# A change to a kernel

A Trainium2 kernel in raw Bass. Each change is traced through the code before it is run; then its result is given, and at the end why.

## The inputs

From the reference program:

~~~python
D_MODEL = 1024
BATCH = 1
SEQ = 512
DEPTH = 1
SB_HEADS = 8
SB_HEAD_DIM = 64
SB_WIDTH = SB_HEADS * SB_HEAD_DIM
SB_BLOCK = 128
GDN_HEADS = 4
GDN_HEAD_DIM = 128
GDN_WIDTH = GDN_HEADS * GDN_HEAD_DIM
GDN_CONV = 4
GDN_CHUNK = 64
D_MIX = SB_WIDTH + GDN_WIDTH
D_IN = 3 * SB_WIDTH + 4 * GDN_WIDTH + 2 * GDN_HEADS
PEER_HEADS = 8
PEER_NKEYS = 128
PEER_EXPERTS = PEER_NKEYS * PEER_NKEYS
PEER_DKEY = 256
PEER_HALF = PEER_DKEY // 2
PEER_TOPK = 16
PEER_TOKEN_BLOCK = 128
EPS = 1e-6
kernel_name = 'hybrid_stickbreak_gdn_peer'
_drawn_inputs = setup_inputs
def setup_inputs(seed: int = 0) -> dict:
    key = jax.random.key(seed)
    ks = jax.random.split(key, 17)
    f32 = jnp.float32
    L = DEPTH
    def nrm(k, shape, scale):
        return jax.random.normal(k, shape, f32) * scale
    def gain(k, shape):
        return 1.0 + 0.02 * jax.random.normal(k, shape, f32)
    dt = jnp.exp(jax.random.uniform(ks[8], (L, GDN_HEADS), f32, math.log(1e-3), math.log(1e-1)))
    return {
        'x': jax.random.normal(ks[0], (BATCH, SEQ, D_MODEL), f32),
        'norm1_g': gain(ks[1], (L, D_MODEL)),
        'w_in': nrm(ks[2], (L, D_MODEL, D_IN), D_MODEL ** -0.5),
        'sb_q_norm_g': gain(ks[3], (L, SB_HEAD_DIM)),
        'sb_k_norm_g': gain(ks[4], (L, SB_HEAD_DIM)),
        'sb_out_norm_g': gain(ks[5], (L, SB_HEAD_DIM)),
        'gdn_conv_w': nrm(ks[6], (L, GDN_CONV, 3 * GDN_WIDTH), GDN_CONV ** -0.5),
        'gdn_a_log': jnp.log(jax.random.uniform(ks[7], (L, GDN_HEADS), f32, 1.0, 16.0)),
        'gdn_dt_bias': dt + jnp.log(-jnp.expm1(-dt)),
        'gdn_out_norm_g': gain(ks[9], (L, GDN_HEAD_DIM)),
        'w_out': nrm(ks[10], (L, D_MIX, D_MODEL), D_MIX ** -0.5),
        'norm2_g': gain(ks[11], (L, D_MODEL)),
        'peer_w_q': nrm(ks[12], (L, D_MODEL, PEER_HEADS * PEER_DKEY), D_MODEL ** -0.5),
        'peer_keys1': nrm(ks[13], (L, PEER_HEADS, PEER_NKEYS, PEER_HALF), PEER_HALF ** -0.5),
        'peer_keys2': nrm(ks[14], (L, PEER_HEADS, PEER_NKEYS, PEER_HALF), PEER_HALF ** -0.5),
        'peer_u': nrm(ks[15], (L, PEER_EXPERTS, D_MODEL), D_MODEL ** -0.5),
        'peer_v': nrm(ks[16], (L, PEER_EXPERTS, D_MODEL), PEER_TOPK ** -0.5),
    }
def setup_inputs(seed=0):
    import zlib
    import numpy as np
    out = dict(_drawn_inputs(seed))
    spreads = {}
    factors = {'sb_q_norm_g': 5.552,
     'sb_k_norm_g': 6.448,
     'sb_out_norm_g': 3.399,
     'gdn_out_norm_g': 15.256,
     'norm2_g': 13.034}
    for name, (base, spread) in spreads.items():
        noise = np.random.default_rng([zlib.crc32(name.encode()), seed]).standard_normal(out[name].shape)
        drawn = base * np.exp(spread * noise) if base else spread * noise
        out[name] = __import__('jax').numpy.asarray(drawn.astype(out[name].dtype))
    for name, factor in factors.items():
        out[name] = (out[name] * factor).astype(out[name].dtype)
    return out
~~~

## The kernel

This version passes the check below. Parts that the changes do not touch are left out, as marked.

~~~python
import math
from contextlib import ExitStack
import concourse.bass as bass
from concourse import mybir
ALU = mybir.AluOpType
ACT = mybir.ActivationFunctionType
AX = mybir.AxisListType
F32 = mybir.dt.float32
I32 = mybir.dt.int32
U32 = mybir.dt.uint32
P = 128
D = 1024
T = 512
NT = T // P
DC = D // P
SBH, SBD = 8, 64
SBW = SBH * SBD
GH, GD = 4, 128
GW = GH * GD
CONV = 4
EPS = 1e-6
COL_GQ, COL_Z = 3 * SBW, 3 * SBW + 3 * GW
COL_AB = COL_Z + GW
PH, NKEYS, HALF, TOPK = 8, 128, 128, 16
KEY_BITS = 7
NS = 2 * PH
SEL = PH * TOPK
NEG = -1.0e30
LOWEST = -3.0e38
NL = 7
KB = 256
GT = 2
NG = NT // GT
TG = GT * P
BLOCK_COL = {"gq": COL_GQ, "gk": COL_GQ + GW, "gv": COL_GQ + 2 * GW, "z": COL_Z,
             "sq": 0, "sk": SBW, "sv": 2 * SBW}
CHANNELS = ("gq", "gk", "gv")
BLOCKS = [["gk", "gq", "gv", "z", "sk", "sq", "sv"], ["sk", "sq", "sv", "gk", "gq", "gv", "z"]]
WCOLS = 256
NBLK = 2 * len(BLOCKS[0])
NUNIT = 2 * NBLK
WRING = [3, 2]
AT_ONCE = [4, 2, 1, 1]
def step_heads(t, i):
    n = AT_ONCE[t]
    return [i % 2 + 2 * (hh + n * (i // 2)) for hh in range(n)]
UH = 2
UK = UH * TOPK
NQ = P // UK
LAG = UK + 4
UNITS = NT * PH // UH
ZG, ZW = 36, 32
CHOOSE_AT, CHOOSE_EVERY = SEL - 20, 14
LINKS = 13
def link_places():
    at = {}
    first = {(i, h): (i - 1) * SEL + CHOOSE_AT + CHOOSE_EVERY * h for i in range(1, NT) for h in range(PH)}
    first.update({(0, h): 24 + CHOOSE_EVERY * (h - 3) for h in range(3, PH)})
    first[0, 2] = 9
    for choice, n in first.items():
        for link in range(LINKS):
            at.setdefault(n + link, []).append(choice + (link,))
    for link in range(LINKS):
        at.setdefault(1 + link // 2, []).append((0, 1, link))
    return at
LINK_AT = link_places()
CHOICES = [(0, 0)] + sorted({choice[:2] for links in LINK_AT.values() for choice in links})
SOFT_BEFORE = 8
WEIGH_BEFORE, WEIGH_AFTER = [UK - 4, UK - 3, UK - 2], [1, 2, 3]
SOFT = {UK * (k + 1) - SOFT_BEFORE: k for k in range(UNITS)}
def spread(main, extra):
    out, j = [], 0
    for i, m in enumerate(main):
        out.append(m)
        want = len(extra) * (i + 1) // len(main)
        out += extra[j:want]
        j = want
    return out
def unit(g, u):
    b, k = divmod(u, 2)
    return BLOCKS[g][b // 2], b % 2, k
def unit_of(g, name, part, k):
    return 4 * BLOCKS[g].index(name) + 2 * part + k
def inverse(t):
    return [("bc", t, 0), ("kk", t, 0)] + [(kind, t, lv) for lv in range(NL) for kind in ("x", "y")]
def recur(t):
    return [("nw", t, 0), ("vn", t, 0), ("os", t, 0), ("st", t, 0), ("on", t, 0)]
def stick(tiles, ahead):
    steps = [(t, i) for t in tiles for i in range(SBH // AT_ONCE[t])]
    out = []
    for k in range(len(steps) + ahead + 1):
        for kind, behind in (("z", 0), ("r", ahead), ("o", ahead + 1), ("sp", 1)):
            if 0 <= k - behind < len(steps):
                out.append((kind,) + steps[k - behind])
    return out
STICKS = [step[1:] for tiles in ([0, 1], [2, 3]) for step in stick(tiles, 2) if step[0] == "z"]
def route(t):
    return [("h2T", t, 0), ("h2T", t, 1), ("q", t, 0), ("q", t, 1), ("s", t, 0), ("q", t, 2), ("s", t, 1),
            ("q", t, 3), ("s", t, 2), ("s", t, 3)]
def first_group():
    after = {0: [("ga", 0, 0)], 1: [("silu", 0, 0), ("ga", 0, 1)], 4: [("silu", 0, 3), ("sqr", 0, 0)],
             5: [("ss", 0, 0), ("silu", 0, 4), ("ga", 0, 2)], 8: [("silu", 0, 7), ("sqr", 0, 1)],
             9: [("ss", 0, 1), ("silu", 0, 8)],
             10: [("silu", 0, 9), ("qk", 0, 0), ("qk", 1, 0)], 13: [("mv", 0, 0)], 14: [("mv", 1, 0), ("mk", 0, 0)],
             15: [("mk", 1, 0)], 18: [("sn", 0, 1)], 19: [("sn", 1, 1)], 20: [("sback", 0, 1)],
             21: [("sback", 1, 1)], 22: [("sn", 0, 0)], 23: [("sn", 1, 0)], 24: [("sback", 0, 0)], 25: [("sback", 1, 0)]}
# ... lines 107 to 125 left out
HELD = {("st", 1, 0): 1, ("add", 1, 0): 8, ("add", 1, 1): 8, ("n2", 1, 0): 8}
LAST_QUERIES = {26: ("q", 0, 3), 27: ("s", 0, 3), 28: ("q", 1, 2), 29: ("s", 1, 2), 30: ("q", 1, 3), 31: ("s", 1, 3)}
# ... lines 128 to 144 left out
SCALE_AT, BEGIN = 32, 40
DELTA = 143
LEVELS = DELTA + 8
RECUR = LEVELS + 4 * NL
MIXED = RECUR + 20
END = MIXED + 14
# ... lines 151 to 206 left out
def layer_kernel(nc, x, norm1_g, w_in, w_ab, sb_q_norm_g, sb_k_norm_g, sb_out_norm_g, gdn_conv_w, gdn_a_log,
                 gdn_dt_bias, gdn_out_norm_g, w_out, norm2_g, peer_w_q, keys_t, peer_u, peer_v, out):
    x_d = x[0].rearrange("(t p) d -> p t d", p=P)
    out_d = out[0].rearrange("(t p) d -> p t d", p=P)
# ... lines 211 to 213 left out
    BEFORE, AT = first_group(), places()
    ORDER = BEFORE + [step for n in sorted(AT) for step in AT[n]]
# ... lines 216 to 222 left out
    BEFORE_USES = {b: max(n for step, (bb, n) in USE.items() if bb == b) for b in (4, 5, 6, 7)}
    UNITS_DONE = [step for step in ORDER if step[0] == "proj" and unit(step[1], step[2])[0] in CHANNELS]
    NORMED = [step for step in ORDER if step[0] == "sn"]
    with ExitStack() as ctx:
        def sb(name, shape, dt=F32):
            return ctx.enter_context(nc.sbuf_tensor(name, shape, dt))
        def sem(name):
            return ctx.enter_context(nc.semaphore(name))
        arena = sb("arena", [P, 211 * KB])
        def at(kb, *shape):
            n = math.prod(shape)
            o = int(kb * KB)
            v = arena[:, o:o + n]
            if len(shape) == 2:
                v = v.rearrange("p (a b) -> p a b", a=shape[0])
            elif len(shape) == 3:
                v = v.rearrange("p (a b c) -> p a b c", a=shape[0], b=shape[1])
            return v
        xs = at(0, NT, D)
        S = at(189, GH, P)
# ... lines 243 to 245 left out
        swap = at(202.5, P)
# ... lines 247 to 271 left out
        def of_tiles(i0, i1, i2, i3):
            return [at(k, GH, P) for k in (i0, i1, i2, i3)]
# ... lines 274 to 285 left out
        UB, VB = 8, 10
        TAIL = NT * SEL - UK
        v_row = [at(16 + 4 * i if i < 8 else 203 + 4 * (i - 8), D) for i in range(VB)]
        u_row = [at(48 + 4 * i, D) for i in range(UB)]
        FIRST = 8
        first_row = [at(k, D) for k in (122, 126, 174, 80, 84, 170, 178, 182)]
        EARLY, EARLY_AT = 8, 29
        zrows = [at(80, UK * ZG), at(84.5, UK * ZG)]
# ... lines 294 to 327 left out
        psum = ctx.enter_context(nc.psum_tensor("psum", [P, 8, 512], F32))
        bank = [psum[:, i] for i in range(8)]
# ... lines 330 to 338 left out
        s = {n: sem(n) for n in (
# ... lines 340 to 343 left out
            "h2_rdy", "h2p_rdy", "e_out", "u_free", "v_free",
            "linked", "weighed", "gel_rdy", "z_clear", "y_half", "y_out", "last_out", "stored")}
        def filled(kind, t, i=0, slot=0):
            b, n = USE[kind, t, i, slot]
            return bank_full[b], n
        def read(kind, t, i=0, slot=0):
            b, n = USE[kind, t, i, slot]
            return bank_read[b], n
        def bank_for(kind, t, i=0, slot=0):
            return bank[USE[kind, t, i, slot][0]]
        def heads(v):
            return v.rearrange("p (h i) -> p h i", h=GH)
        def half_of(v, lv, second):
            return v.rearrange("p (n two z) -> p n two z", two=2, z=1 << lv)[:, :, second]
        def halves_of(v, lv, second):
            return v.rearrange("p h (n two z) -> p (h n) two z", two=2, z=1 << lv)[:, :, second]
        def linked(t, h, link):
            return s["linked"], CHOICES.index((t, h)) * LINKS + link + 1
        def of(g):
            return slice(g * GT, (g + 1) * GT)
        def u_place(n):
            if n < FIRST:
                return first_row[n], first_in[n], 1
            return u_row[n % UB], u_in[n % UB], (n - FIRST) // UB + 1
        def v_place(n):
            m = n - TAIL
            if m < 0:
                return v_row[n % VB], v_in[n % VB], n // VB + 1, n - VB + 1
            s_, turn_ = m % (VB + UB), m // (VB + UB)
            if s_ < UB:
                return u_row[s_], tail_in[s_], turn_ + 1, n - VB - UB + 1 if turn_ else 0
            return v_row[s_ - UB], v_in[s_ - UB], TAIL // VB + turn_ + 1, n - VB - UB + 1
        def unit_rows(j):
            group, place = j % NQ, j // NQ
            return group, place, group * (UK // NQ) + place
        pars = [(cwc[:], gdn_conv_w),
                (abc[:, 0:GH], gdn_a_log[0].partition_broadcast(P)),
                (abc[:, GH:2 * GH], gdn_dt_bias[0].partition_broadcast(P)),
                (ggc[:], gdn_out_norm_g[0].rearrange("(p o) -> p o", o=1))]
        for k, g in enumerate((sb_q_norm_g, sb_k_norm_g, sb_out_norm_g)):
            for half in range(2):
                pars.append((sgc[half * SBD:(half + 1) * SBD, k:k + 1], g[0].rearrange("(p o) -> p o", o=1)))
        block = ctx.enter_context(nc.Block())
        @block.sync
        def _(sp):
            def w_block(g, b):
                block_ = BLOCK_COL[BLOCKS[g][b // 2]] // WCOLS + b % 2
                slot = b % WRING[g]
                if b >= WRING[g]:
                    sp.wait_ge(*filled("proj", g, 2 * (b - WRING[g]) + 1))
                sp.dma_start(wbuf[g][slot], w_in[block_]).then_inc(w_block_in[g][slot], 16)
            for t in range(GT):
                sp.dma_start(xs[:, t], x_d[:, t]).then_inc(x_in[t], 16)
            w_block(0, 0)
            sp.dma_start(g1c[:], norm1_g).then_inc(s["g1_in"], 16)
# ... lines 399 to 403 left out
            for t in range(GT, NT):
                sp.dma_start(xs[:, t], x_d[:, t]).then_inc(x_in[t], 16)
            for c in range(5, DC):
                sp.dma_start(w_out_s[0][c], w_out_d[:, c]).then_inc(s["wout_in"], 16)
# ... lines 408 to 414 left out
            sp.wait_ge(*filled("sback", 1, 0))
            for half in range(2):
                for c in range(DC):
                    sp.dma_start(w_q_h[half][c], w_q_d[:, c, half * NS // 2 * HALF:(half + 1) * NS // 2 * HALF]).then_inc(s["wq_in"], 16)
            sp.dma_start(keysT, keys_t[0].rearrange("a d n -> d a n")).then_inc(s["keys_in"], 16)
            sp.wait_ge(*filled("os", 0))
# ... lines 421 to 425 left out
            sp.dma_start(w_out_s[1][2], w_out_d[:, 2]).then_inc(s["wout_in"], 16)
            for t in range(GT, NT):
                sp.wait_ge(*filled("y", t, NL - 1))
                sp.wait_ge(*read("qk", t))
            for c in (3, 4):
                sp.dma_start(w_out_s[1][c], w_out_d[:, c]).then_inc(s["wout_in"], 16)
            sp.wait_ge(*filled("mk", 3))
            sp.wait_ge(*filled("mv", 3))
            for c in range(5, DC):
                sp.dma_start(w_out_s[1][c], w_out_d[:, c]).then_inc(s["wout_in"], 16)
            sp.wait_ge(*filled("os", 3))
            for c in (0, 1):
                sp.dma_start(w_out_s[1][c], w_out_d[:, c]).then_inc(s["wout_in"], 16)
            sp.wait_ge(*read("st", 3))
            sp.wait_ge(s["on_rdy"], NT)
            for c in (0, 1, 2, 6):
                sp.dma_start(w_q_s[c], w_q_d[:, c]).then_inc(s["wq_in"], 16)
            sp.wait_ge(*filled("mix", 3, 1))
            sp.dma_start(keysT, keys_t[0].rearrange("a d n -> d a n")).then_inc(s["keys_in"], 16)
            sp.wait_ge(*filled("wo", 3, 1))
            for c in (3, 4, 5, 7):
                sp.dma_start(w_q_s[c], w_q_d[:, c]).then_inc(s["wq_in"], 16)
            for i in range(NT):
                for half in range(2 if i < NT - 1 else 1):
                    cols = slice(half * 512, (half + 1) * 512)
                    sp.wait_ge(s["y_out"], 2 * i + half + 1)
                    for q in range(NQ):
                        sp.dma_start(out_d[q * UK:(q + 1) * UK, i, cols], xs[q::NQ, i, cols]).then_inc(s["stored"], 16)
            sp.wait_ge(s["stored"], 16 * 2 * NQ * NT)
        @block.gpsimd
        def _(pool):
            pool.memset(ones[:], 1.0)
            pool.drain()
            def tri(dst, src, op, base, cm, step, fill):
                return pool.affine_select(out=dst, in_=src, compare_op=op, fill=fill, base=base,
                                          pattern=[[step, P]], channel_multiplier=cm)
            tri(ident[:], ones[:], ALU.is_equal, 0, 1, -1, 0.0).then_inc(s["ident_rdy"], 1)
            pool.memset(nones, -1.0)
            pool.memset(sb_mask, 0.0)
            pool.memset(causal_add[:], 0.0)
            pool.memset(lv_mask, 1.0)
            pool.memset(halo, 0.0)
            pool.drain()
            tri(ntri_ge[:], nones, ALU.is_ge, 0, 1, -1, 0.0)
            tri(tri_gt[:], ones[:], ALU.is_gt, 0, 1, -1, 0.0)
            tri(tri_le[:], ones[:], ALU.is_ge, 0, -1, 1, 0.0)
            tri(causal_add[:], causal_add[:], ALU.is_ge, 0, -1, 1, NEG)
            tri(sb_mask, sb_mask, ALU.is_gt, 0, -1, 1, NEG)
            pool.affine_select(out=quarter, in_=ones[:, 0:NQ], compare_op=ALU.is_ge, fill=0.0, base=0,
                               pattern=[[-UK, NQ]], channel_multiplier=1)
            for lv in range(NL):
                z = 1 << lv
                n = P // (2 * z)
                m = lv_mask[:, lv].rearrange("p (b h z) -> p b h z", b=n, h=2)
                pool.memset(m[:, :, 1], 0.0)
                pool.drain()
# ... lines 482 to 486 left out
            pool.affine_select(out=quarter, in_=quarter, compare_op=ALU.is_ge, fill=0.0, base=UK - 1,
                               pattern=[[UK, NQ]], channel_multiplier=-1)
            pool.tensor_copy(swap.rearrange("p (r q) -> p r q", q=NQ), ident[:].rearrange("p (q r) -> p r q", q=NQ))
            pool.iota(iota[:], pattern=[[NKEYS, TOPK]], base=0, channel_multiplier=0,
                      allow_small_or_imprecise_dtypes=True)
            pool.drain()
            pool.engine_nop().then_inc(s["consts"], 1)
            def gather_u(i, c):
                n = i * SEL + c
                if c % TOPK == 0:
                    pool.wait_ge(*linked(i, c // TOPK, 11))
# ... lines 498 to 503 left out
                elif n == 6:
                    for half in range(2):
                        pool.wait_ge(*filled("mix", 1, half))
                elif FIRST <= n < FIRST + UB - 1:
                    pool.wait_ge(s["wo_part"], n - FIRST + 1)
                elif n == FIRST + UB - 1:
                    pool.wait_ge(*filled("wo", 1, 1))
                if n >= FIRST + UB:
                    pool.wait_ge(s["u_free"], n - UB + 1)
                row, landed, _ = u_place(n)
                pool.indirect_dma_start(row, None, u_d, bass.IndirectOffsetOnAxis(ap=eid[i % 2][:, c:c + 1], axis=0)
                                        ).then_inc(landed, 16)
            def gather_v(k, j):
                n = k * UK + j
                at_ = unit_rows(j)[2]
                if j == 0:
                    pool.wait_ge(*linked(k * UH // PH, k * UH % PH + UH - 1, 12))
                row, landed, _, free = v_place(n)
                if free > 0:
                    pool.wait_ge(s["v_free"], free)
                if TAIL <= n < TAIL + UB:
                    pool.wait_ge(s["u_free"], NT * SEL - UB + n - TAIL + 1)
                pool.indirect_dma_start(row, None, v_d,
                                        bass.IndirectOffsetOnAxis(ap=eidT[k % (2 * PH // UH)][:, at_:at_ + 1], axis=0)
                                        ).then_inc(landed, 16)
            for n in range(NT * SEL + LAG):
                if n < NT * SEL:
                    gather_u(*divmod(n, SEL))
                if n == UK // 2:
                    pool.memset(zrows[0], 0.0)
                    pool.memset(zrows[1], 0.0).then_inc(s["z_clear"], 1)
                if n == EARLY_AT:
                    pool.wait_ge(*filled("q", 1, 1))
# ... lines 537 to 541 left out
        def _(pe):
            def claim(kind, t, i=0, slot=0):
                b, n = USE[kind, t, i, slot]
                if n > 1:
                    pe.wait_ge(bank_read[b], n - 1)
                return bank[b]
            def project(g, u):
                name, part, k = unit(g, u)
# ... lines 550 to 562 left out
            def gate_steps(g, i):
                if i == 0:
                    ps = claim("ga", g, 0)
                    pe.wait_ge(s["wab_in"], 16)
                    for dc in range(DC):
                        pe.wait_ge(*read("ht", g, dc))
                    for k in range(GT):
                        for dc in range(DC):
                            mm = pe.matmul(ps[:, k * 2 * GH:(k + 1) * 2 * GH], hT[g][:, dc, k * P:(k + 1) * P], wab[:, dc],
                                           start=dc == 0, stop=dc == DC - 1)
                    mm.then_inc(filled("ga", g, 0)[0], 1)
                elif i == 2:
                    ps = claim("ga", g, 2)
                    pe.wait_ge(s["consts"], 1)
                    pe.wait_ge(s["gate_dve"], 3 * g + 2)
                    gall = g_[:, of(g)].rearrange("p t h -> p (t h)")
                    n = GT * GH
                    pe.matmul(ps[:, 0:n], tri_le[:], gall, start=True, stop=True)
                    pe.matmul(ps[:, n:2 * n], tri_gt[:], gall, start=True, stop=True)
                    pe.matmul(ps[:, 2 * n:3 * n], ones[:], gall, start=True, stop=True).then_inc(filled("ga", g, 2)[0], 1)
            def attention(kind, t, i):
                n, w = STICKS.index((t, i)), AT_ONCE[t] * P
# ... lines 585 to 623 left out
            def delta(kind, t, i):
# ... lines 625 to 701 left out
                elif kind == "os":
# ... lines 703 to 705 left out
                    for h in range(GH):
                        pe.matmul(a[:, cols[h]], qdT[t][:, h], S[:, h], start=True, stop=False)
                        mm = pe.matmul(a[:, cols[h]], attnT[t][:, h], nv[t][:, h], start=False, stop=True)
                    mm.then_inc(filled("os", t)[0], 1)
                elif kind == "st":
                    b = claim("st", t)
                    pe.wait_ge(*read("vn", t))
                    for h in range(GH):
                        mm = pe.matmul(b[:, cols[h]], kd[t][:, h], nv[t][:, h], start=True, stop=True)
                    mm.then_inc(filled("st", t)[0], 1)
            def step_(kind, t, i):
                if kind == "ht":
                    ps = claim("ht", t, i)
                    pe.wait_ge(s["diag_rdy"], t + 1)
                    for k in range(GT):
                        mm = pe.matmul(ps[:, k * P:(k + 1) * P], xs[:, GT * t + k, i * P:(i + 1) * P], diag[t][:, k], start=True, stop=True)
                    mm.then_inc(filled("ht", t, i)[0], 1)
                elif kind == "proj":
# ... lines 724 to 726 left out
                elif kind == "ss":
                    ps = claim("ss", t, i)
                    pe.wait_ge(s["gsq_rdy"], 2 * t + i + 1)
                    for k in range(GT):
                        for h in range(GH):
                            mm = pe.matmul(ps[:, k * GH + h:k * GH + h + 1], gsq[t][:, h, k * P:(k + 1) * P], ones[:, 0:1],
                                           start=True, stop=True)
                    mm.then_inc(filled("ss", t, i)[0], 1)
                elif kind == "sback":
# ... lines 736 to 743 left out
                elif kind == "mix":
# ... lines 745 to 752 left out
                    mm.then_inc(filled("mix", t, i)[0], 1)
                elif kind == "wo" and t == 1:
                    if i == 0:
                        both = [claim("wo", 1, half) for half in range(2)]
                        for a in range(2):
                            pe.wait_ge(*read("mix", 1, a))
                        for c in range(DC):
                            for half in range(2):
                                mm = pe.matmul(both[half], mixT[1][:, c], w_out_s[0][c][:, half * 512:(half + 1) * 512],
                                               start=c == 0, stop=c == DC - 1)
                                if c == DC - 1 and half == 0:
                                    mm.then_inc(filled("wo", 1, 0)[0], 1)
                            if c < DC - 1:
# ... lines 766 to 782 left out
                elif kind == "q":
# ... lines 784 to 786 left out
                            pe.wait_ge(*read("h2T", t, a))
                    if i % 2 == 0:
                        pe.wait_ge(s["wq_in"], 16 * DC * (3 if t >= GT else 1 + i // 2))
                    for j in range(4 * i, 4 * i + 4):
                        for c in range(DC):
                            w = w_q_s[c] if t >= GT else w_q_h[i // 2][c]
                            at_ = j if t >= GT else j % (NS // 2)
                            mm = pe.matmul(ps[:, j % 4 * P:(j % 4 + 1) * P], w[:, at_ * HALF:(at_ + 1) * HALF], h2T[t][:, c],
                                           start=c == 0, stop=c == DC - 1)
                    mm.then_inc(filled("q", t, i)[0], 1)
                elif kind == "s":
                    ps = claim("s", t, i)
                    pe.wait_ge(*read("q", t, i))
                    pe.wait_ge(s["keys_in"], 16 * (t // GT + 1))
                    for j in range(4 * i, 4 * i + 4):
                        mm = pe.matmul(ps[:, j % 4 * NKEYS:(j % 4 + 1) * NKEYS], qs[t % 2][:, j], keysT[:, j], start=True, stop=True)
                    mm.then_inc(filled("s", t, i)[0], 1)
                elif kind in ("bc", "kk", "qk", "x", "y", "mk", "mv", "nw", "vn", "os", "st"):
                    delta(kind, t, i)
            def load_y(i):
                if i:
                    pe.wait_ge(s["y_out"], 2 * i)
                else:
                    for b in (6, 7):
                        pe.wait_ge(bank_read[b], BEFORE_USES[b])
                for half in range(2):
                    pe.wait_ge(*read("wo", i, half))
                    pe.matmul(bank[6 + half], swap, xs[:, i, half * 512:(half + 1) * 512], start=True,
                              stop=False, skip_group_check=True)
            def rows(k, j):
                if j == 0:
                    pe.wait_ge(s["weighed"], 6 * (k + 1))
                last = k % (SEL // UK) == SEL // UK - 1 and j + NQ == UK
                order = [(half, jj) for half in range(2) for jj in range(j, j + NQ)]
                if k * UK + j + NQ == NT * SEL:
                    order = [(half, jj) for jj in range(j, j + NQ) for half in range(2)]
                for half, jj in order:
                    n = k * UK + jj
                    group, place, at_ = unit_rows(jj)
                    z0 = at_ * ZG - place * (ZG - ZW)
                    row, landed, times, _ = v_place(n)
                    if half == 0:
                        pe.wait_ge(landed, 16 * times)
                    mm = pe.matmul(bank[6 + half][group * UK:(group + 1) * UK],
                                   zrows[k % 2][:, z0:z0 + ZW],
                                   row[:, half * 512:(half + 1) * 512],
                                   start=False, stop=last, skip_group_check=True)
                    if half:
                        mm.then_inc(s["v_free"], 1)
                    elif last and jj == j + NQ - 1:
                        mm.then_inc(s["y_half"], 1)
            pe.wait_ge(s["ident_rdy"], 1)
            for step in BEFORE:
                step_(*step)
            for n in range(NT * SEL + LAG):
                i, c = divmod(n - LAG - 2, SEL)
                if c == 0 and 0 <= i < NT:
                    load_y(i)
                for step in AT.get(n, []):
                    step_(*step)
                k, j = divmod(n - LAG, UK)
                if k >= 0 and j % NQ == NQ - 1:
                    rows(k, j - NQ + 1)
        @block.scalar
        def _(act):
            def gate_steps(g, i):
                tiles = of(g)
                if i == 1:
                    act.wait_ge(s["par_in"], 16 * len(pars))
                    act.preload_act_table_set("natural_log_exp_and_others")
                    if g == 0:
                        act.activation(ea, abc[:, 0:GH], ACT.Exp)
                    act.wait_ge(s["gate_dve"], 3 * g + 1)
                    act.activation(gt2[:, tiles], gt2[:, tiles], ACT.Exp)
                    act.activation(gt3[:, tiles], ab[:, tiles, GH:], ACT.Exp, scale=-1.0)
                    act.drain()
                    act.activation(gt2[:, tiles], gt2[:, tiles], ACT.Ln, bias=1.0).then_inc(s["gate_act"], 1)
                elif i == 2:
                    act.wait_ge(*filled("ga", g, 2))
                    act.preload_act_table_set("natural_log_exp_and_others")
                    sums = bank_for("ga", g, 2)[:, 0:3 * GT * GH].rearrange("p (a t h) -> p a t h", a=3, t=GT)
                    act.mul(ngc[:, tiles], sums[:, 0], -1.0)
                    act.activation(egc[:, tiles], sums[:, 0], ACT.Exp)
                    act.activation(ekd[:, tiles], sums[:, 1], ACT.Exp)
                    act.activation(etot[:, tiles], sums[:, 2], ACT.Exp).then_inc(read("ga", g, 2)[0], 1)
                    act.wait_ge(s["rs_rdy"], 2 * g + 1)
                    act.activation(lnrs[:, tiles], rs_k[:, tiles], ACT.Ln).then_inc(s["gate_act"], 1)
            def projected(g, u):
                name, part, k = unit(g, u)
                ps = bank_for("proj", g, u)[:, 0:TG]
# ... lines 877 to 888 left out
            def silu(g, u):
                name, part, k = unit(g, u)
                n = UNITS_DONE.index(("proj", g, u))
                act.wait_ge(s["conv_done"], n + 1)
                dst = {"gk": gkT, "gq": gqT, "gv": gvT}[name][g][:, 2 * part + k]
                act.activation(dst, conv[g][n % 2], ACT.Silu).then_inc(s["silu_done"], 1)
            def attention(kind, t, i):
                n, g = STICKS.index((t, i)), t // GT
                width = (t + 1) * AT_ONCE[t] * P
                if kind == "z":
# ... lines 899 to 901 left out
                    act.wait_ge(*filled("z", t, i))
                    if n >= 2 and g == 0:
                        act.wait_ge(s["r_ps"], n - 1)
                    elif n >= 2:
# ... lines 906 to 921 left out
            def step_(kind, t, i):
                g = t // GT
                if kind == "xsq":
# ... lines 925 to 928 left out
                    for k in range(0 if t else 1, GT):
                        n = GT * t + k
                        act.wait_ge(x_in[n], 16)
                        ins = act.activation(junk[t][k], xs[:, n], ACT.Square, accum_out=xss[:, n:n + 1])
                    ins.then_inc(s["xss_rdy"], 1)
                elif kind == "ht":
                    if t == 0 and i == 0:
                        act.wait_ge(s["g1_in"], 16)
                    act.wait_ge(*filled("ht", t, i))
# ... lines 938 to 1001 left out
                elif kind == "mix":
                    act.wait_ge(*filled("mix", t, i))
                    if t == 3 and i == 0:
                        act.wait_ge(*filled("wo", 2, 1))
                    gain = ggc[:] if i else sgc[:, 2:3]
                    act.activation(mixT[t][:, 4 * i:4 * i + 4], heads(bank_for("mix", t, i)), ACT.Copy, scale=gain
                                   ).then_inc(read("mix", t, i)[0], 1)
                elif kind == "h2T":
                    act.wait_ge(*filled("h2T", t, i))
                    if t == 1 and i == 0:
                        act.wait_ge(s["u_free"], FIRST)
                    elif t and i == 0:
                        act.wait_ge(*filled("q", t - 1, 3))
                    act.copy(h2T[t][:, 4 * i:4 * i + 4], heads(bank_for("h2T", t, i))).then_inc(read("h2T", t, i)[0], 1)
                elif kind == "q":
                    act.wait_ge(*filled("q", t, i))
                    if t >= 2:
                        act.wait_ge(*linked(t - 2, PH - 1, 3))
                    elif t == 1 and i == 0:
                        act.wait_ge(s["u_free"], 2)
                    act.copy(qs[t % 2][:, 4 * i:4 * i + 4], heads(bank_for("q", t, i))).then_inc(read("q", t, i)[0], 1)
                elif kind == "s":
                    act.wait_ge(*filled("s", t, i))
                    act.copy(qs[t % 2][:, 4 * i:4 * i + 4], heads(bank_for("s", t, i))).then_inc(read("s", t, i)[0], 1)
                    if t == 0 and i == 0:
                        load_h2(0)
            def soft(k):
                v = gates[k * UK // SEL % 2][:, k * UK % SEL:k * UK % SEL + UK]
                act.wait_ge(*linked(k * UH // PH, k * UH % PH + UH - 1, 7))
                act.activation(v, v, ACT.Exp).then_inc(s["e_out"], 1)
            def finish(i):
                for half in range(2):
                    if half:
                        act.wait_ge(s["v_free"], SEL * (i + 1))
                    else:
                        act.wait_ge(s["y_half"], i + 1)
                    act.copy(xs[:, i, half * 512:(half + 1) * 512], bank[6 + half]).then_inc(s["y_out"], 1)
            def load_h2(i):
                act.wait_ge(s["h2_rdy"], i + 1)
                if i:
                    act.wait_ge(s["u_free"], i * SEL)
                else:
                    for b in (4, 5):
                        act.wait_ge(bank_read[b], BEFORE_USES[b])
                for half in range(2):
                    ins = act.copy(bank[4 + half], h2[:, half * 512:(half + 1) * 512])
                ins.then_inc(s["h2p_rdy"], 1)
            def gelu(k):
                c = slice(k % (SEL // UK) * UK, (k % (SEL // UK) + 1) * UK)
                act.wait_ge(s["u_free"], (k + 1) * UK)
                act.activation(gel[:, c], dots[:, c], ACT.Gelu).then_inc(s["gel_rdy"], 1)
            for step in BEFORE:
                step_(*step)
            for n in range(NT * SEL + 1):
                i, c = divmod(n, SEL)
                if i and c == 0 and i < NT:
                    load_h2(i)
                if n and n % UK == 0:
                    gelu(n // UK - 1)
                    act.preload_act_table_set("natural_log_exp_and_others")
                if i and c == LAG:
                    finish(i - 1)
                if n in SOFT:
                    soft(SOFT[n])
                for step in AT.get(n, []):
                    step_(*step)
            act.wait_ge(s["y_half"], NT)
            act.copy(xs[:, NT - 1, 0:512], bank[6]).then_inc(s["y_out"], 1)
            act.wait_ge(s["last_out"], 1)
            for q in range(NQ):
                act.dma_start(out_d[q * UK:(q + 1) * UK, NT - 1, 512:1024], xs[q::NQ, NT - 1, 512:1024]).then_inc(s["stored"], 16)
        @block.vector
        def _(dve):
            def rsqrt(dst, v, n, add):
                t = st[:, 2, 0:dst.shape[-1]]
                w = st[:, 1, 0:dst.shape[-1]]
                dve.tensor_scalar(w, v, n, add, ALU.mult, ALU.add)
                dve.drain()
                dve.tensor_scalar(dst.bitcast(I32), w.bitcast(I32), 1, None, ALU.arith_shift_right)
                dve.drain()
                dve.tensor_scalar(dst.bitcast(I32), dst.bitcast(I32), -1.0, float(0x5F3759DF), ALU.mult, ALU.add)
                dve.drain()
                for _ in range(3):
                    dve.tensor_tensor(t, dst, dst, ALU.mult)
                    dve.drain()
                    dve.scalar_tensor_tensor(t, t, -0.5, w, ALU.mult, ALU.mult)
                    dve.drain()
                    dve.scalar_tensor_tensor(dst, t, 1.5, dst, ALU.add, ALU.mult)
                    dve.drain()
            def scale_x(g):
                n = GT * g
                if g == 0:
                    dve.wait_ge(x_in[0], 16)
                    dve.tensor_tensor_reduce(junk[0][0], xs[:, 0], xs[:, 0], 1.0, 0.0, ALU.mult, ALU.add, xss[:, 0:1])
                dve.wait_ge(s["xss_rdy"], g + 1)
                dve.drain()
                rsqrt(xsc[:, n:n + GT], xss[:, n:n + GT], 1.0 / D, EPS)
                if g == 0:
# ... lines 1100 to 1126 left out
            def gate_steps(g, i):
                tiles = of(g)
                if i == 0:
                    dve.wait_ge(*filled("ga", g, 0))
                    dve.wait_ge(s["par_in"], 16 * len(pars))
                    ps = bank_for("ga", g, 0)[:, 0:GT * 2 * GH].rearrange("p (t c) -> p t c", t=GT)
                    dve.tensor_copy(ab[:, tiles], ps).then_inc(read("ga", g, 0)[0], 1)
                    dve.drain()
                    dve.tensor_tensor(gt1[:, tiles], ab[:, tiles, 0:GH], abc[:, GH:].unsqueeze(1).to_broadcast([P, GT, GH]), ALU.add)
                    dve.drain()
                    dve.scalar_tensor_tensor(gt2[:, tiles], gt1[:, tiles], -1.0, gt1[:, tiles], ALU.mult, ALU.min).then_inc(s["gate_dve"], 1)
                elif i == 1:
                    dve.wait_ge(s["gate_act"], 2 * g + 1)
                    dve.drain()
                    dve.scalar_tensor_tensor(gt1[:, tiles], gt1[:, tiles], 0.0, gt2[:, tiles], ALU.max, ALU.add)
                    dve.tensor_scalar(gt3[:, tiles], gt3[:, tiles], 1.0, None, ALU.add)
                    dve.tensor_scalar(nea, ea, -1.0, None, ALU.mult)
                    dve.drain()
                    dve.reciprocal(beta[:, tiles], gt3[:, tiles])
                    dve.tensor_tensor(g_[:, tiles], gt1[:, tiles], nea.unsqueeze(1).to_broadcast([P, GT, GH]), ALU.mult)
                    dve.drain()
                    dve.engine_nop().then_inc(s["gate_dve"], 1)
                else:
                    dve.wait_ge(s["gate_act"], 2 * g + 2)
                    dve.drain()
                    dve.scalar_tensor_tensor(nbe[:, tiles], egc[:, tiles], -1.0, beta[:, tiles], ALU.mult, ALU.mult)
                    dve.tensor_tensor(ekd[:, tiles], ekd[:, tiles], rs_k[:, tiles], ALU.mult)
                    dve.tensor_tensor(brs[:, tiles], beta[:, tiles], rs_k[:, tiles], ALU.mult)
                    dve.tensor_tensor(ngc[:, tiles], ngc[:, tiles], lnrs[:, tiles], ALU.add)
                    dve.drain()
                    dve.tensor_tensor(nbe[:, tiles], nbe[:, tiles], rs_k[:, tiles], ALU.mult)
                    dve.drain()
                    dve.engine_nop().then_inc(s["gate_dve"], 1)
# ... lines 1160 to 1188 left out
            def attention(t, i):
                n, g = STICKS.index((t, i)), t // GT
                width = (t + 1) * AT_ONCE[t] * P
                e, z = ez[g][n % 2][:, 0:width], bank_for("z", t, i)[:, 0:width]
                dve.wait_ge(s["l_rdy"], n + 1)
                if n >= 2:
                    dve.wait_ge(s["r_ps"], n - 1)
                dve.scalar_tensor_tensor(sp_[g][n % 2][:, 0:width], z, 0.0, e, ALU.max, ALU.add).then_inc(s["sp_rdy"], 1)
# ... lines 1197 to 1285 left out
            def norm2(t):
                xt = xs[:, t]
                if t >= 1:
                    dve.wait_ge(s["h2p_rdy"], t)
                    dve.wait_ge(*filled("h2T", t - 1, 1))
                if t == 0:
                    dve.wait_ge(s["g2_in"], 16)
                dve.drain()
                dve.tensor_tensor_reduce(h2, xt, xt, 1.0, 0.0, ALU.mult, ALU.add, st[:, 3, 0:1])
                dve.drain()
                rsqrt(st[:, 0, 0:1], st[:, 3, 0:1], 1.0 / D, EPS)
                dve.scalar_tensor_tensor(h2, xt, st[:, 0, 0:1], g2b, ALU.mult, ALU.mult).then_inc(s["h2_rdy"], 1)
            def step_(kind, t, i):
                g = t // GT
                if kind == "xsc":
                    scale_x(t)
                elif kind == "proj" and unit(t, i)[0] in CHANNELS:
                    conv_unit(t, i)
                elif kind == "ga":
                    gate_steps(t, i)
                elif kind == "ss":
                    lengths(t, i)
                elif kind == "sn":
                    dve.wait_ge(s["sq_rdy"], NORMED.index(("sn", t, i)) + 1)
                    v, sq = stage["sk" if i else "sq"][g], squares[g]
                    if g == 0:
                        v, sq = v[:, t], sq[:, t]
                    norm_heads(v, sq, 1.0 if i else SBD ** -0.5).then_inc(s["snorm"], 1)
                elif kind == "sp":
                    attention(t, i)
                elif kind == "osn" and t >= GT:
                    dve.wait_ge(s["osq_rdy"], t + 1)
                    norm_heads(osb[g] if t >= GT else osb[g][:, t], osb_sq[t], 1.0).then_inc(s["osn_rdy"], 1)
                elif kind == "add":
                    dve.wait_ge(*filled("wo", t, i))
                    xv = xs[:, t, i * 512:(i + 1) * 512]
                    dve.tensor_tensor(xv, xv, bank_for("wo", t, i), ALU.add).then_inc(read("wo", t, i)[0], 1)
                elif kind == "n2":
                    norm2(t)
                elif kind == "choose":
                    for link in range(LINKS):
                        choose(0, 0, link)
                elif kind in ("bc", "kk", "qk", "x", "y", "st", "on"):
                    delta(kind, t, i)
# ... lines 1330 to 1415 left out
            for n in range(NT * SEL):
# ... lines 1417 to 1419 left out
                row, landed, times = u_place(n)
                dve.wait_ge(landed, 16 * times)
                dve.tensor_tensor_reduce(row, row, h2p, 1.0, 0.0, ALU.mult, ALU.add, dots[:, c:c + 1]).then_inc(s["u_free"], 1)
                for step in HELD:
                    if HELD[step] == n:
# ... lines 1425 to 1433 left out
            for link in range(3, 6):
                weigh(UNITS - 1, link)
            dve.wait_ge(s["v_free"], NT * SEL)
            dve.tensor_copy(xs[:, NT - 1, 512:1024], bank[7]).then_inc(s["last_out"], 1)
_OUTS = ((1, T, D), "float32")
def kernel(**inputs):
# ... lines 1440 to 1453 left out
    for name in ("x", "norm1_g", "w_in", "w_ab", "sb_q_norm_g", "sb_k_norm_g", "sb_out_norm_g", "gdn_conv_w", "gdn_a_log",
# ... lines 1455 to 1457 left out
        args.append(nc.dram_tensor(f"in_{name}", v.shape, _mybir.dt.from_np(v.dtype), kind="ExternalInput").ap())
    out = nc.dram_tensor("out_0", _OUTS[0], _mybir.dt.from_np(_np.dtype(_OUTS[1])), kind="ExternalOutput").ap()
# ... lines 1460 to 1463 left out
~~~

## The check

Each version is built for the chip and then run in the instruction-level simulator with its race detector on. The run must end, and the outputs must be finite and agree with the reference within bounds. A version can fail by a data race, a semaphore race, a deadlock, NaN or inf, wrong values, a read of memory that it has not written, or a refusal by the build. The simulator fills memory that was never written with NaN and refuses most reads of bytes that still belong to an earlier tile.

## Change 1, to the kernel above

~~~diff
--- before.py
+++ after.py
@@ -450,8 +450,15 @@
                     cols = slice(half * 512, (half + 1) * 512)
                     sp.wait_ge(s["y_out"], 2 * i + half + 1)
                     for q in range(NQ):
-                        sp.dma_start(out_d[q * UK:(q + 1) * UK, i, cols], xs[q::NQ, i, cols]).then_inc(s["stored"], 16)
-            sp.wait_ge(s["stored"], 16 * 2 * NQ * NT)
+                        if half == 0:
+                            sp.dma_start(out_d[q * UK:(q + 1) * UK, i, cols], xs[q::NQ, i, cols]).then_inc(s["stored"], 16)
+                        else:
+                            sp.dma_start(out_d[q * UK:q * UK + UK // 2, i, cols], xs[P // 2 + q::NQ, i, cols]).then_inc(s["stored"], 16)
+                            sp.dma_start(out_d[q * UK + UK // 2:(q + 1) * UK, i, cols], xs[q:P // 2:NQ, i, cols]).then_inc(s["stored"], 16)
+            sp.wait_ge(s["last_out"], 1)
+            for q in range(NQ):
+                sp.dma_start(out_d[q * UK:q * UK + UK // 2, NT - 1, 512:1024], xs[P // 2 + q::NQ, NT - 1, 512:1024]).then_inc(s["stored"], 16)
+            sp.wait_ge(s["stored"], 16 * 3 * NQ * NT)
         @block.gpsimd
         def _(pool):
             pool.memset(ones[:], 1.0)
@@ -811,29 +818,25 @@
                         pe.wait_ge(bank_read[b], BEFORE_USES[b])
                 for half in range(2):
                     pe.wait_ge(*read("wo", i, half))
-                    pe.matmul(bank[6 + half], swap, xs[:, i, half * 512:(half + 1) * 512], start=True,
+                pe.matmul(bank[6], swap, xs[:, i, 0:512], start=True, stop=False, skip_group_check=True)
+                for low, high in ((0, P // 2), (P // 2, 0)):
+                    pe.matmul(bank[7][low:low + P // 2], swap[:, high:high + P // 2], xs[:, i, 512:1024], start=True,
                               stop=False, skip_group_check=True)
-            def rows(k, j):
+            def row(k, j):
+                n = k * UK + j
                 if j == 0:
                     pe.wait_ge(s["weighed"], 6 * (k + 1))
-                last = k % (SEL // UK) == SEL // UK - 1 and j + NQ == UK
-                order = [(half, jj) for half in range(2) for jj in range(j, j + NQ)]
-                if k * UK + j + NQ == NT * SEL:
-                    order = [(half, jj) for jj in range(j, j + NQ) for half in range(2)]
-                for half, jj in order:
-                    n = k * UK + jj
-                    group, place, at_ = unit_rows(jj)
-                    z0 = at_ * ZG - place * (ZG - ZW)
-                    row, landed, times, _ = v_place(n)
-                    if half == 0:
-                        pe.wait_ge(landed, 16 * times)
-                    mm = pe.matmul(bank[6 + half][group * UK:(group + 1) * UK],
-                                   zrows[k % 2][:, z0:z0 + ZW],
-                                   row[:, half * 512:(half + 1) * 512],
-                                   start=False, stop=last, skip_group_check=True)
+                last = k % (SEL // UK) == SEL // UK - 1 and j + NQ >= UK
+                group, place, at_ = unit_rows(j)
+                z0 = at_ * ZG - place * (ZG - ZW)
+                data, landed, times, _ = v_place(n)
+                pe.wait_ge(landed, 16 * times)
+                for half, g in enumerate((group, (group + NQ // 2) % NQ)):
+                    mm = pe.matmul(bank[6 + half][g * UK:(g + 1) * UK], zrows[k % 2][:, z0:z0 + ZW],
+                                   data[:, half * 512:(half + 1) * 512], start=False, stop=last, skip_group_check=True)
                     if half:
                         mm.then_inc(s["v_free"], 1)
-                    elif last and jj == j + NQ - 1:
+                    elif last and j == UK - 1:
                         mm.then_inc(s["y_half"], 1)
             pe.wait_ge(s["ident_rdy"], 1)
             for step in BEFORE:
@@ -845,8 +848,9 @@
                 for step in AT.get(n, []):
                     step_(*step)
                 k, j = divmod(n - LAG, UK)
-                if k >= 0 and j % NQ == NQ - 1:
-                    rows(k, j - NQ + 1)
+                if k >= 0 and (k % (SEL // UK) or j >= 2):
+                    for jj in range(0 if j == 2 and k % (SEL // UK) == 0 else j, j + 1):
+                        row(k, jj)
         @block.scalar
         def _(act):
             def gate_steps(g, i):
@@ -1069,7 +1073,7 @@
             act.copy(xs[:, NT - 1, 0:512], bank[6]).then_inc(s["y_out"], 1)
             act.wait_ge(s["last_out"], 1)
             for q in range(NQ):
-                act.dma_start(out_d[q * UK:(q + 1) * UK, NT - 1, 512:1024], xs[q::NQ, NT - 1, 512:1024]).then_inc(s["stored"], 16)
+                act.dma_start(out_d[q * UK + UK // 2:(q + 1) * UK, NT - 1, 512:1024], xs[q:P // 2:NQ, NT - 1, 512:1024]).then_inc(s["stored"], 16)
         @block.vector
         def _(dve):
             def rsqrt(dst, v, n, add):
~~~

### Trace

1. The diff by hunk.
 - Sync stores: half 1 of tiles 0 to 2 becomes two DMAs per `q`. A wait on `last_out` and four stores of tile 3, half 1 are added. The final count on `stored` becomes `16 * 3 * NQ * NT`.
 - `load_y`: both `read("wo", ...)` waits come first, bank 6 gets one matmul, and bank 7 gets two matmuls of 64 output partitions.
 - `rows` becomes `row`: one row per call, with bank 7 written at quadrant `(group + NQ // 2) % NQ`.
 - PE loop: rows are issued every iteration, with a catch-up at `j == 2` of each tile's first unit.
 - Scalar tail: its four stores now cover only the second 16 rows of each 32.

2. Constants: UK = 32, NQ = 4, SEL = 128, LAG = 36, 16 units, four units per tile.

3. Does bank 7's new layout match between `load_y` and `row`? `swap` column 4r+q selects token 32q+r, so bank 6 partition m = 4r+q holds that token.
 - The bank 7 matmuls use `(low, high)` = (0, 64), then (64, 0): partitions 0..63 take `swap` columns 64..127, and 64..127 take 0..63. Bank 7 partition m' therefore holds permuted row (m+64) mod 128.
 - In `row`, j = 0 has group 0, place 0, at_ 0, z0 = 0: bank 6 partitions 0..31, bank 7 partitions 64..95. The offset is 64.
 - j = 13 has group 1, place 3, at_ 11, z0 = 396 - 12 = 384: bank 6 partitions 32..63, bank 7 96..127.
 - j = 31 has group 3, place 7, at_ 31, z0 = 1116 - 28 = 1088, ending at 1120 of 1152: bank 6 96..127, bank 7 32..63.
 The window inside a quadrant is the same for both banks, so the sums land on the rows seeded for them.

4. Do the `start=True` matmuls erase each other in bank 7? The Trainium skill's PSUM page gives the cleared zone as the bank times the quadrants written. The first clears and sets quadrants 0 and 1, the second 2 and 3. All 512 columns are written, so every later `start=False` row finds its bits set and accumulates. Output starts 0 and 64 with 64 columns are 32-aligned; operands are a 128-partition `swap` slice and 512 columns of `xs`, one bank wide.

5. Stores. Half 1 first piece: `xs[P // 2 + q::NQ]` is partitions 64+q+4r', r' = 0..15, holding permuted row q+4r', which is token 32q+r'. The destination `out_d[q * UK:q * UK + UK // 2]` is exactly that. Second piece: `xs[q:P // 2:NQ]` holds permuted row 64+q+4r', token 32q+16+r', and goes to `q * UK + UK // 2` onward. Shapes are [16, 512] on both sides.
 For tile 3 the loop has `range(1)`, so only half 0 goes there. Sync sends the first pieces of half 1 and scalar the second, on disjoint rows.

6. Count on `stored`: tiles 0 to 2 issue 4 + 8 = 12 DMAs each, 36 in all. Tile 3 issues 4 + 4 on sync and 4 on scalar, 12. The total of 48 × 16 = 768 equals 16 × 3 × 4 × 4. The one wait is for the full total, so no partial mixture of two queues can satisfy it.

7. Is tile 3's half 1 finished before sync reads it? `dve.tensor_copy(xs[:, NT - 1, 512:1024], bank[7]).then_inc(s["last_out"], 1)` follows a wait on `v_free` of 512, and both storing engines wait on `last_out`. Sync first needs `y_out` at 7, which scalar posts without waiting for sync. No cycle there.

8. Does any row precede its seed? `load_y(i)` runs at n - 36 = 128i + 2, before rows in that iteration. With k % 4 == 0, j = 0 and 1 are skipped; at j = 2 the range is 0..2, so rows 0, 1, 2 follow the seed. j = 3 then runs alone. For k = 1, j = 0 runs at n = 68. Last trip: n = 547, n - 36 = 511, k = 15, j = 31. Every row is issued once, in order.

9. Does the earlier issue create a deadlock? `row(k, 0)` waits for `weighed` at 6(k+1), now at iteration 32k+36 for units not first in a tile, and 38 within a first unit; the old point was 32k+39. `WEIGH_AFTER` suggests vector iterations up to 32k+35, and `gelu(k)` is at scalar iteration 32k+32. The `weigh` body, the vector loop's call lines and the pool's `gather_v` call lines are left out. Printed: the old rows with j % 4 == 3 already ran at their own iteration, so the others gain no tighter distance to their gathers than those had. The `gather_u` waits visible on PE steps end at n = 15, before 36; later ones are on `linked` and `u_free`. Nothing printed closes a loop through PE steps at 32k+37..39, though placements are unseen.

10. Is `y_half` early? It is posted by bank 6's matmul of j = 31 in the tile's last unit. The tensor page states that matmuls complete in program order, so all of bank 6 is done. The remaining write is to bank 7, while scalar reads bank 6: different banks, no collision. Bank 7 is read at `v_free >= SEL * (i + 1)`, and the increment sits on the half 1 matmul of each row.

11. Is bank 7 reseeded while being read? `load_y(i)` waits `y_out` at 2i, posted after both copies of tile i-1. For i = 0 it waits `bank_read` of banks 6 and 7. Hoisting the two `wo` waits removes neither; no increment of PE's lay between them.

12. Slot reuse: `v_free` reaches n+1 only after both halves of row n, and half 0 precedes half 1 in the queue. `gather_v` waits for that count before refilling, and `pe.wait_ge(landed, 16 * times)` now stands before both matmuls. A slot's next DMA cannot add to `landed` before the old row is consumed. `zrows` reuse is in left-out lines, but the count's meaning is unchanged.

13. Flags: `last` holds for j = 28..31 of each tile's fourth unit, the final row of each quadrant in both banks. Names: `rows` is no longer called; `data` replaces the tile that would clash with `row`.

14. Weighing: the riskiest new access is the quadrant-rotated write into bank 7, closed by `((0, P // 2), (P // 2, 0))` in `load_y` and by the matching stores. No fault was found. The residual doubt is hidden scheduling around the earlier `weighed` wait. The forecast is that the version passes.

Verdict before the run: it passes the check (chance of passing: 92 in 100).

### Result

The version passed the check. It also gave the right result on a Trainium2 chip.

## Why change 1 passed

A near version failed with a data race:

~~~text
PsumBankConflict: PSUM bank conflict (core 0): PE WRITE(psum) and the earlier Activation READ(psum) both use PSUM bank 6, partitions 0-31, and nothing orders them: the earlier instruction is Activation instruction #350 and engine PE is only synchronized with Activation instructions through #349.
Prior Instruction I-9467 : ACT TensorCopy wait:S[y_half]>=1 out=[dt.float32@arena_set:[[54016, 128], [1, 512]]] in=[dt.float32@psum_set+3072:[[4096, 128], [1, 512]]]  update:S[y_out]++1
[cut]
~~~

From that version to this one:

~~~diff
--- before.py
+++ after.py
@@ -849,6 +849,7 @@
                     step_(*step)
                 k, j = divmod(n - LAG, UK)
-                if k >= 0:
-                    row(k, j)
+                if k >= 0 and (k % (SEL // UK) or j >= 2):
+                    for jj in range(0 if j == 2 and k % (SEL // UK) == 0 else j, j + 1):
+                        row(k, jj)
         @block.scalar
         def _(act):
~~~

The fragile place is a tile boundary. After row 127 of tile 0 posts `y_half`, Scalar copies bank 6 out in `finish(0)`. Nothing in `row` waits for that copy; only `load_y(1)` does, through `pe.wait_ge(s["y_out"], 2 * i)`. It runs when `c == 0`, where `n - LAG - 2` is a multiple of 128, so two iterations after the first row of the new tile would be due.

The new loop skips `j` 0 and 1 in a tile's first unit and issues rows 0 to 2 at `j == 2`, after `load_y`. The near version called `row(k, j)` at once. For `k = 4, j = 0` (n = 164) that writes bank 6, partitions 0-31, exactly the quadrant in the message. The read there waits `S[y_half]>=1` and updates `y_out`, so it is tile 0's copy, #350, with PE synchronized only through #349. The printed part of the message does not name the PE write, but of the rows due before `load_y(1)` only that one writes this quadrant of bank 6.

The Trainium skill's PSUM page forbids two engines on one bank and quadrant at once; code and message agree. Seeding after rows 0 and 1 would also have overwritten their sums. In the kernel before the change, the first `rows` call of a unit came at `j = 3`, after `load_y`.

The trace in hindsight. The forecast was right. Step 8 decided it: "rows 0, 1, 2 follow the seed", together with step 11, where `load_y(i)` waits `y_out` at 2i after both copies. Step 14 ranked the rotated bank 7 write as riskiest, while the near run broke at the ordering of step 8. Step 9 rested on left-out lines (`weigh`, the vector loop, the `gather_v` calls), and step 12 on the unseen `zrows` reuse. The pass settles the deadlock doubt in step 9 and shows no race over `zrows` in the simulator; the separate chip run gave the right result.

To carry over. When accumulating matmuls are moved earlier, check at each tile boundary that the first one still follows the seeding matmul, and the wait for the previous copy out of that bank that the seeding function carries.
